# A change to a kernel

A Trainium2 kernel in Tile. Each change is traced through the code before it is run; then its result is given, and at the end why.

## The inputs

From the reference program:

~~~python
D_MODEL = 2048
BATCH = 1
SEQ = 512
DEPTH = 1
CONV_WIDTH = 3
CONV_GROUPS = 8
D_CONV = D_MODEL // 2
HGRN_HEADS = 8
HGRN_DK = 128
HGRN_DV = (D_MODEL // 2) // HGRN_HEADS
D_HGRN_K = HGRN_HEADS * HGRN_DK
D_HGRN_V = HGRN_HEADS * HGRN_DV
CHUNK = 64
D_FF = ((8 * D_MODEL // 3 + 255) // 256) * 256
N_MOD = 6
EPS = 1e-6
SPLITS = (D_CONV, D_CONV, D_CONV, D_HGRN_K, D_HGRN_K, D_HGRN_V, D_HGRN_V, D_MODEL, D_MODEL)
D_IN = sum(SPLITS)
kernel_name = "hybrid_conv_hgrn2_gated_merge_block"
_drawn_inputs = setup_inputs
def setup_inputs(seed: int = 0) -> dict:
    key = jax.random.key(seed)
    ks = jax.random.split(key, 20)
    def nrm(k, shape, fan_in):
        return jax.random.normal(k, shape, jnp.float32) * (fan_in ** -0.5)
    def gain(k, shape):
        return 1.0 + 0.02 * jax.random.normal(k, shape, jnp.float32)
    return {
        "x": jax.random.normal(ks[0], (BATCH, SEQ, D_MODEL), jnp.float32),
        "c": jax.random.normal(ks[1], (BATCH, D_MODEL), jnp.float32),
        "w_ada": nrm(ks[2], (DEPTH, D_MODEL, N_MOD * D_MODEL), D_MODEL) * 0.5,
        "b_ada": 0.02 * jax.random.normal(ks[3], (DEPTH, N_MOD * D_MODEL), jnp.float32),
        "norm_mix_g": gain(ks[4], (DEPTH, D_MODEL)),
        "w_in": nrm(ks[5], (DEPTH, D_MODEL, D_IN), D_MODEL),
        "conv_w": nrm(ks[6], (DEPTH, CONV_WIDTH, D_CONV), CONV_WIDTH),
        "lb_param": jax.random.normal(ks[7], (DEPTH + 1, D_HGRN_K), jnp.float32),
        "gnorm_g": gain(ks[8], (DEPTH, HGRN_DV)),
        "w_conv_out": nrm(ks[9], (DEPTH, D_CONV, D_MODEL), D_CONV),
        "w_hgrn_out": nrm(ks[10], (DEPTH, D_HGRN_V, D_MODEL), D_HGRN_V),
        "w_o": nrm(ks[11], (DEPTH, D_MODEL, D_MODEL), D_MODEL),
        "norm_ffn_g": gain(ks[12], (DEPTH, D_MODEL)),
        "w_ffn_gate": nrm(ks[13], (DEPTH, D_MODEL, D_FF), D_MODEL),
        "w_ffn_up": nrm(ks[14], (DEPTH, D_MODEL, D_FF), D_MODEL),
        "w_ffn_down": nrm(ks[15], (DEPTH, D_FF, D_MODEL), D_FF),
        "norm_final_g": gain(ks[16], (D_MODEL,)),
    }
def setup_inputs(seed=0):
    import zlib
    import numpy as np
    out = dict(_drawn_inputs(seed))
    spreads = {}
    factors = {'norm_mix_g': 7.437,
     'lb_param': 21.726,
     'gnorm_g': 200.0,
     'norm_ffn_g': 64.0,
     'norm_final_g': 24.111}
    for name, (base, spread) in spreads.items():
        noise = np.random.default_rng([zlib.crc32(name.encode()), seed]).standard_normal(out[name].shape)
        drawn = base * np.exp(spread * noise) if base else spread * noise
        out[name] = __import__('jax').numpy.asarray(drawn.astype(out[name].dtype))
    for name, factor in factors.items():
        out[name] = (out[name] * factor).astype(out[name].dtype)
    return out
~~~

## The kernel

This version passes the check below. Parts that the changes do not touch are left out, as marked.

~~~python
import itertools
from contextlib import ExitStack
import concourse.bass as bass
import concourse.tile as tile
from concourse import mybir
from concourse._compat import with_exitstack
F32 = mybir.dt.float32
F32R = mybir.dt.float32r
U32 = mybir.dt.uint32
AF = mybir.ActivationFunctionType
ALU = mybir.AluOpType
P = 128
T = 512
D = 2048
KC = 16
EPS = 1e-6
LEVELS = (32, 16, 8, 4, 2, 1)
NLV = len(LEVELS) + 1
# ... lines 19 to 28 left out
NS = 8
# ... lines 30 to 41 left out
COL_C = 0
COL_B = 16
COL_GM = 112
COL_GF = 128
COL_GL = 144
COL_GN = 160
COL_LB = 161
COL_CW = 177
NCOL = 201
GUARD_T = 2.0 ** -32
# ... lines 52 to 58 stand in the diff
    def nm(s):
        cnt[0] += 1
        return f"{s}{cnt[0]}"
    pp = ctx.enter_context(tc.tile_pool(name="persist", bufs=1, reuse_waits="tile"))
    xpool = ctx.enter_context(tc.tile_pool(name="xact", bufs=8, reuse_waits="tile"))
    s1 = ctx.enter_context(ExitStack())
    r1 = ctx.enter_context(ExitStack())
    opool = r1.enter_context(tc.tile_pool(name="acto", bufs=8, side="right", reuse_waits="tile"))
    rc = r1.enter_context(ExitStack())
    cp = rc.enter_context(tc.tile_pool(name="const", bufs=1, side="right", reuse_waits="tile"))
    wmp = rc.enter_context(tc.tile_pool(name="wmod", bufs=2, side="right", reuse_waits="tile"))
    hpool = s1.enter_context(tc.tile_pool(name="acth", bufs=16, reuse_waits="tile"))
    sump = s1.enter_context(tc.tile_pool(name="sums", bufs=1, reuse_waits="tile"))
    rawp = s1.enter_context(tc.tile_pool(name="wraw", bufs=3, reuse_waits="tile"))
    wp = s1.enter_context(tc.tile_pool(name="wts", bufs=3, reuse_waits="tile"))
    s1w = s1.enter_context(ExitStack())
    def work_pool(stack):
        return stack.enter_context(tc.tile_pool(name=nm("actb"), bufs=5, reuse_waits="tile"))
    bpool = work_pool(s1w)
    sums_ = {"t": sump.tile([P, T], F32, name="accs")}
    pools = {"x": xpool, "b": bpool, "o": opool, "h": hpool}
    def psum_pools(stack, *kinds):
        return [stack.enter_context(tc.tile_pool(name=f"{k}ps{nm('')}", bufs=n, space=bass.MemoryType.PSUM, reuse_waits="tile"))
                for k, n in kinds]
    ps1 = ctx.enter_context(ExitStack())
    psp = {}
    psp["aux"], psp["mm"] = psum_pools(ps1, ("aux", 2), ("mm", 3))
    def act(dt=F32, shape=(P, 2, T), g="b"):
        return pools[g].tile(list(shape), dt, tag="act" + g, name=nm(g))
    def aux(shape=(P, T)):
        return psp["aux"].tile(list(shape), F32, tag="aux", name=nm("x"))
    def mmt(shape=(P, 2, T)):
        return psp["mm"].tile(list(shape), F32, tag="mm", name=nm("m"))
    V, S, G, TE = nc.vector, nc.scalar, nc.gpsimd, nc.tensor
    cfs = cp.tile([P, 512 + 64 * NLV], F32, name="cfs")
# ... lines 94 to 110 stand in the diff
        return t.rearrange("p a b -> p (a b)")
    wlist = []
    wstate = {"dma": 0, "prep": 0, "use": 0, "raw": {}, "hl": {}}
    def w_pair(shape):
        return [wp.tile(list(shape), F32R, tag=t, name=nm(t)) for t in ("hi", "lo")]
    def w_dma():
        i = wstate["dma"]
        if i >= len(wlist):
            return
        raw = rawp.tile([P, 1024], F32, tag="raw", name=nm("wr"))
# ... lines 121 to 124 left out
    def w_prep():
# ... lines 126 to 130 left out
        raw = wstate["raw"].pop(i)
        hi, lo = w_pair((P, 4, 256))
        nw = wlist[i].shape[-1]
        S.copy(flat(hi)[:, 0:nw], raw[:, 0:nw])
        V.tensor_tensor(flat(lo)[:, 0:nw], raw[:, 0:nw], flat(hi)[:, 0:nw].bitcast(F32), op=ALU.subtract)
        wstate["hl"][i] = (hi, lo)
        wstate["prep"] = i + 1
    def next_w(look=LOOK):
        i = wstate["use"]
        while wstate["prep"] <= min(i + look, len(wlist) - 1):
            w_prep()
        while wstate["dma"] <= min(i + look + 1, len(wlist) - 1):
            w_dma()
        wstate["use"] = i + 1
        return wstate["hl"].pop(i)
    background = []
    slow = {"gen": None, "rate": 0.0, "credit": 0.0, "edge": True, "done": 0}
    def slow_step(used=0.0, k=None):
        slow["credit"] = min(max(slow["credit"] + slow["rate"] - used, -6.0), 6.0)
        while slow["gen"] is not None and (slow["credit"] >= MODS_COST or k == "all"):
            slow["credit"] -= MODS_COST
            try:
                next(slow["gen"])
            except StopIteration:
                slow["gen"] = None
    def slow_until(cond):
        while slow["gen"] is not None and not cond():
            try:
                next(slow["gen"])
            except StopIteration:
                slow["gen"] = None
    def bg(n=1):
        used = 0.0
        for _ in range(n):
            while background:
                try:
                    used += next(background[0]) or 0.0
                    break
                except StopIteration:
                    background.pop(0)
# ... lines 171 to 174 left out
    def split(src, g="b"):
        hi, lo = act(F32R, g=g), act(F32R, g=g)
        S.copy(flat(hi), flat(src))
        V.tensor_tensor(flat(lo), flat(src), flat(hi).bitcast(F32), op=ALU.subtract)
        return hi, lo
    def kslice(pairs, kc):
        hi, lo = pairs[kc // 2]
        return hi[:, kc % 2, :], lo[:, kc % 2, :]
    ALL = slice(0, T)
    HALF = (slice(0, T // 2), slice(T // 2, T))
    def mm3(ps, w, kc, n, a, first, last, tok=ALL):
        hi, lo = w
        ah, al = a[0][:, tok], a[1][:, tok]
        wh = hi[:, kc, n * P:(n + 1) * P]
        wl = lo[:, kc, n * P:(n + 1) * P]
        TE.matmul(ps, wh, ah, start=first, stop=False)
        TE.matmul(ps, wh, al, start=False, stop=False)
        TE.matmul(ps, wl, ah, start=False, stop=last)
    def proj(pairs, nkq, k0=0, nbg=1):
        ps = mmt()
        for kq in range(nkq):
            w = next_w()
            for kc in range(4):
                a = kslice(pairs, k0 + kq * 4 + kc)
                for n in range(2):
                    mm3(ps[:, n, :], w, kc, n, a, kq == 0 and kc == 0, kq == nkq - 1 and kc == 3)
            bg(nbg)
        return ps
    def proj_tok(pairs, tok, hook):
        ps = mmt()
        for kq in range(4):
            w = next_w()
            for kc in range(4):
                a = kslice(pairs, kq * 4 + kc)
                for n in range(2):
                    mm3(ps[:, n, tok], w, kc, n, a, kq == 0 and kc == 0, kq == 3 and kc == 3, tok)
            hook()
        return ps
    def rstd(ps, n, t, tok=ALL):
        S.activation(t[:, tok], ps, AF.Sqrt, bias=epsc, scale=1.0 / n)
        V.reciprocal(t[:, tok], t[:, tok])
        return t
    def bc2(a):
        return a.unsqueeze(1).to_broadcast([P, 2, T])
    def winblk(j):
        return [win[j, kq] for kq in range(4)]
    panels = [[24], [20, 4, 8], [24, 20, 4, 8], [24, 20, 4, 8], [24, 20, 4, 8]]
    for n in range(KC):
        g = n // 4
        wlist.append(wst[n][:, 0:512 if g else 768])
        if g and n % 4 < len(panels[g]):
            wlist.append(win[panels[g][n % 4], g - 1])
    wlist.extend(win[b, 3] for b in panels[4])
    for hp in range(4):
        if hp:
            wlist.extend(winblk(12 + hp) + winblk(16 + hp) + winblk(24 + hp) + winblk(20 + hp))
        for j in CONV[hp]:
# ... lines 232 to 241 stand in the diff
    ms = aux()
    accx = None
    for j in range(8):
        xp = act(g="x")
        nc.sync.dma_start(xp, xt[j])
        sq = act()
        S.activation(flat(sq), flat(xp), AF.Square)
        if j % 2 and j < A1:
            V.tensor_tensor(flat(sq), flat(accx), flat(sq), op=ALU.add)
        accx = sq
        if j >= A1 or j % 2:
# ... lines 253 to 289 stand in the diff
        hi, lo = w
        for kc in range(4):
            ah, al = kslice(h, kq * 4 + kc)
            f, l = first and kc == 0, last and kc == 3
            for t in range(4):
                ts_ = slice(t * P, (t + 1) * P)
                TE.matmul(ps[:, t, :], ah[:, ts_], hi[:, kc, :], start=f and t % 2 == 0, stop=False, skip_group_check=True)
                TE.matmul(ps[:, t, :], al[:, ts_], hi[:, kc, :], start=False, stop=False, skip_group_check=True)
                TE.matmul(ps[:, t, :], ah[:, ts_], lo[:, kc, :], start=False, stop=l, skip_group_check=True)
    def part_add(b, ps):
        if b not in part:
            part[b] = act(F32, (P, 4, 256) if b == 20 else (P, 2, T))
            S.copy(flat(part[b]), flat(ps))
        else:
            V.tensor_tensor(flat(part[b]), flat(part[b]), flat(ps), op=ALU.add)
    def panel(b, kq):
        w = next_w(1)
        if b == 20:
            ps = mmt((P, 4, 256))
            v_block(ps, w, kq, True, True)
        else:
            ps = mmt()
            for kc in range(4):
                a = kslice(h, kq * 4 + kc)
                for m in range(2):
# ... lines 315 to 328 stand in the diff
            part_add(24, pg)
        if g and n % 4 < len(panels[g]):
# ... lines 331 to 336 stand in the diff
    V.tensor_tensor(lt, col[:, COL_LB:COL_LB + 8], col[:, COL_LB + 8:COL_LB + 16], op=ALU.max)
    V.tensor_tensor(lbc[:, 8:16], col[:, COL_LB:COL_LB + 8], lt, op=ALU.subtract)
    V.tensor_tensor(lbc[:, 16:24], col[:, COL_LB + 8:COL_LB + 16], lt, op=ALU.subtract)
    S.activation(lbc[:, 8:24], lbc[:, 8:24], AF.Exp)
    V.tensor_tensor(lbc[:, 24:32], lbc[:, 8:16], lbc[:, 16:24], op=ALU.add)
    V.reciprocal(lbc[:, 32:40], lbc[:, 24:32])
    lbv = lbc[:, 40:48]
    olb = lbc[:, 48:56]
    V.tensor_tensor(lbv, lbc[:, 8:16], lbc[:, 32:40], op=ALU.mult)
    V.tensor_scalar(olb, lbv, -1.0, 1.0, op0=ALU.mult, op1=ALU.add)
    def vproj():
        ps = mmt((P, 4, 256))
        for kq in range(4):
            v_block(ps, next_w(), kq, kq == 0, kq == 3)
            bg()
        return ps
    def evac_qfg(hp, pq, pf, pg):
        E = act(g="x")
        S.activation(flat(E), flat(pf), AF.Exp, scale=-1.0)
        q = act(g="x")
        S.activation(flat(q), flat(pq), AF.Silu)
        sg = act(g="x")
        S.activation(flat(sg), flat(pg), AF.Silu)
        return q, E, sg
    def evac_v(ps):
        v = act(F32, (P, 4, 256), g="x")
        S.copy(flat(v), flat(ps))
# ... lines 364 to 371 left out
    def core(hp, q, E, sg, v):
# ... lines 373 to 382 left out
        V.tensor_scalar(flat(a), flat(f), GUARD_T, GUARD_A, op0=ALU.is_lt, op1=ALU.mult)
        lf = act()
        V.scalar_tensor_tensor(flat(lf), flat(a), 1.0, flat(f), op0=ALU.add, op1=ALU.mult)
        S.activation(flat(lf), flat(lf), AF.Ln)
        V.scalar_tensor_tensor(flat(lf), flat(a), GUARD_C, flat(lf), op0=ALU.mult, op1=ALU.add)
# ... lines 388 to 394 left out
        for li in range(0, NLV, 2):
            xs = []
            for lv in range(li, min(li + 2, NLV)):
# ... lines 398 to 402 left out
                X = act()
# ... lines 404 to 415 left out
            for e in range(2):
                sp = aux((P, 2, 4, 64))
                for i, (xa, xb) in enumerate(xs):
                    for c in range(8):
                        pr = 64 * (c % 2)
# ... lines 421 to 443 left out
        V.tensor_tensor(flat(EA), flat(EA), flat(q), op=ALU.mult)
        V.tensor_tensor(flat(EB), flat(EB), flat(k), op=ALU.mult)
# ... lines 446 to 459 left out
        for e in range(2):
            tp = aux((P, 3, P))
            for c in range(3):
                TE.transpose(tp[:, c, :], EB[:, e, c * P:(c + 1) * P], ident)
            S.copy(kT[:, e, :, :], tp)
        yield 0.2
        for e in range(2):
            kvp = aux((P, 3, P))
            for c in range(3):
                TE.matmul(kvp[:, c, :], kT[:, e, c, :], v[:, c, e * P:(e + 1) * P], start=True, stop=True)
# ... lines 470 to 475 left out
        for e in range(2):
            op = aux((P, 4, P))
            for c in range(4):
                TE.matmul(op[:, c, :], v[:, c, e * P:(e + 1) * P], smat[:, e, c, :], start=True, stop=(c == 0))
                if c:
                    TE.matmul(op[:, c, :], st[:, e, c - 1, :], EA[:, e, c * P:(c + 1) * P], start=False, stop=True)
# ... lines 482 to 486 left out
        for e in range(2):
            mp = aux()
            TE.matmul(mp, ones, sq[:, e, :], start=True, stop=True)
            r = rstd(mp, P, rr[:, e, :])
            V.scalar_tensor_tensor(ot[:, e, :], ot[:, e, :], col[:, COL_GN:COL_GN + 1], r, op0=ALU.mult, op1=ALU.mult)
            yield 4.5
        V.tensor_tensor(flat(ot), flat(ot), flat(sg), op=ALU.mult)
        nc.sync.dma_start(o_dram[hp], ot)
        yield 2.3
    o_dram = [nc.dram_tensor(f"o_scratch_{j}", (P, 2, T), F32).ap() for j in range(4)]
    a_dram = [nc.dram_tensor(f"a_scratch_{j}", (P, 2, T), F32).ap() for j in range(8)]
    u_dram = [nc.dram_tensor(f"u_scratch_{j}", (P, 2, T), F32).ap() for j in range(4)]
    def conv(j):
# ... lines 500 to 502 left out
        else:
            ps = proj(h, 4, nbg=CNBG[j])
            ac = act()
            S.copy(flat(ac), flat(ps))
            ps = proj(h, 4, nbg=CNBG[j])
            V.tensor_tensor(flat(ac), flat(ac), flat(ps), op=ALU.mult)
        y = act()
        for e in range(2):
            cw = [col[:, COL_CW + 8 * t + 2 * j + e:COL_CW + 8 * t + 2 * j + e + 1] for t in range(3)]
            V.tensor_scalar(y[:, e, :], ac[:, e, :], cw[2], None, op0=ALU.mult)
            for t in (1, 0):
                d = 2 - t
                V.scalar_tensor_tensor(y[:, e, d:T], ac[:, e, 0:T - d], cw[t], y[:, e, d:T], op0=ALU.mult, op1=ALU.add)
        ps = proj(h, 4, nbg=CNBG[j])
        V.tensor_tensor(flat(y), flat(y), flat(ps), op=ALU.mult)
# ... lines 518 to 551 stand in the diff
        V.tensor_tensor(modc[:, 64:80], modc[:, 64:80], col[:, COL_GF:COL_GF + 16], op=ALU.mult)
    H = T // 2
    opd = {}
    pend = []
    def pstep():
        while pend:
            try:
                next(pend[0])
                return
            except StopIteration:
                pend.pop(0)
# ... lines 563 to 565 left out
    def m3(ps, wh, wl, ah, al, first, last):
        TE.matmul(ps, wh, ah, start=first, stop=False, skip_group_check=True)
        TE.matmul(ps, wh, al, start=False, stop=False, skip_group_check=True)
        return TE.matmul(ps, wl, ah, start=False, stop=last, skip_group_check=True)
    def cl_unit(w, j, half, o0, o1, first, last):
        hi, lo = w
        for e in range(2):
            ah, al = opd["cl"](j, e, half)
# ... lines 574 to 576 left out
    def st_pass(strassen, order=range(8)):
        ps = next(psp["st"]).tile([P, 8, H], F32, tag="st", name=nm("st"))
        for i, j in enumerate(order):
            w = opd["next"]()
            if strassen(j):
                hi, lo = w
                for o, a_, b_ in PROD:
                    ah, al = opd["pr"](j, a_)
# ... lines 585 to 591 left out
    def st_evac(ps, c, ns=NS):
        m1 = tmp.tile([P, H], F32, tag="m1", name=nm("e"))
        u3 = opd["u3"]()
        S.copy(m1, ps[:, 0, :])
        V.tensor_tensor(c[:, :, 0:H], ps[:, 1:3, :], m1.unsqueeze(1).to_broadcast([P, 2, H]), op=ALU.add)
        yield
        V.tensor_tensor(u3, ps[:, 3, :], c[:, 1, 0:H], op=ALU.add)
        V.tensor_tensor(c[:, 1, 0:H], ps[:, 5, :], c[:, 1, 0:H], op=ALU.add)
        yield
        V.tensor_tensor(c[:, :, H:T], ps[:, 4:6, :], u3.unsqueeze(1).to_broadcast([P, 2, H]), op=ALU.add)
        yield
        V.tensor_tensor(c[:, 1, 0:H], ps[:, 6, :], c[:, 1, 0:H], op=ALU.add)
        if ns < 8:
            V.tensor_tensor(c[:, 1, H:T], ps[:, 7, :], c[:, 1, H:T], op=ALU.add)
    def quad_s(sm, raw, hi, lo):
# ... lines 607 to 612 left out
        V.tensor_tensor(lo[:, 3:7, :], sm, hi[:, 3:7, :].bitcast(F32), op=ALU.subtract)
    def quad_c(raw, hi, lo):
        S.copy(hi[:, 0:4, :], raw)
        V.tensor_tensor(lo[:, 0:4, :], raw, hi[:, 0:4, :].bitcast(F32), op=ALU.subtract)
    sx = [None] * 8
    def h_blk(j, e, half):
        return tuple(t[:, e, HALF[half]] for t in h[j])
    def h_sums(j, y):
        hh, hl = (t.bitcast(F32) for t in h[j])
        V.tensor_tensor(y[:, 0:2, :], hh[:, :, 0:H], hl[:, :, 0:H], op=ALU.add)
        V.tensor_tensor(y[:, 2:4, :], hh[:, :, H:T], hl[:, :, H:T], op=ALU.add)
        return y
    def h_comb(j, y, ya):
        V.scalar_tensor_tensor(y[:, 3, :], ya, -1.0, y[:, 3, :], op0=ALU.mult, op1=ALU.subtract)
        V.tensor_tensor(y[:, 2, :], y[:, 0, :], ya, op=ALU.subtract)
        V.scalar_tensor_tensor(y[:, 0, :], y[:, 3, :], -1.0, y[:, 0, :], op0=ALU.mult, op1=ALU.subtract)
        V.tensor_tensor(y[:, 1, :], y[:, 1, :], y[:, 0, :], op=ALU.subtract)
    def early_sums():
        for j in range(4):
            y = act(F32, (P, 4, H))
# ... lines 633 to 635 left out
            sx[j] = (act(F32R, (P, 4, H), g="o"), act(F32R, (P, 4, H), g="o"))
            S.copy(flat(sx[j][0]), flat(y))
            V.tensor_tensor(flat(sx[j][1]), flat(y), flat(sx[j][0]).bitcast(F32), op=ALU.subtract)
# ... lines 639 to 642 left out
    slow["gen"] = slow_work()
    slow["rate"] = DVE_BUDGET
    for hp in range(4):
# ... lines 646 to 651 left out
        if hp == 3:
            slow["rate"] = CORE_BUDGET
# ... lines 654 to 656 left out
        background.append(core(hp, *qeg, v))
        for j in CONV[hp]:
            conv(j)
    slow["rate"] = DVE_BUDGET
    m_t = []
    for j in range(GCL):
        ps = proj(h, 4, nbg=2)
        m = act(g="x")
        S.activation(flat(m), flat(ps), AF.Sigmoid)
        m_t.append(m)
        if j == max(GCL - 2, 0):
            slow_until(lambda: slow["edge"] and sx[3] is not None)
            slow["rate"] = -1.0
    NG = 15 - GCL
    def gramp(i):
        return GRAMP[i] if i < len(GRAMP) else 8
    GLAST = (4, 5, 6, 7, 0, 1, 2, 3)
    glist = [(g_, j // 2, j % 2, j < gramp(g_)) for g_ in range(NG) for j in range(8)]
    glist.extend((NG, j // 2, j % 2, j >= 4) for j in GLAST)
    gs = {"dma": 0, "prep": 0, "use": 0, "raw": {}, "hl": {}, "sm": lambda: act(shape=(P, 8, P))[:, 0:4, :]}
    def g_dma():
        i = gs["dma"]
        raw = rawp.tile([P, 1024], F32, tag="raw", name=nm("wr"))
        nc.sync.dma_start(raw, wgt[glist[i][0], glist[i][1]])
# ... lines 681 to 683 left out
    def g_prep():
# ... lines 685 to 687 left out
        _, _, u, strassen = glist[i]
        raw = gs["raw"].pop(i)[:, u, :, :]
# ... lines 690 to 694 left out
        gs["hl"][i] = (hi, lo)
        gs["prep"] = i + 1
    def next_g():
# ... lines 698 to 703 left out
        return gs["hl"].pop(i)
    for _ in range(GPRE):
        g_dma()
    for _ in range(GP2):
# ... lines 708 to 712 left out
    sg = ctx.enter_context(ExitStack())
    gw = sg.enter_context(tc.tile_pool(name="gw", bufs=2, reuse_waits="tile"))
    gs["sm"] = lambda: gw.tile([P, 4, P], F32, tag="sm", name=nm("us"))
    sxp = sg.enter_context(tc.tile_pool(name="sx", bufs=8, side="right", reuse_waits="tile"))
    tmp = sg.enter_context(tc.tile_pool(name="gt", bufs=1, side="right", reuse_waits="tile"))
    psg = ctx.enter_context(ExitStack())
    st2 = [psg.enter_context(tc.tile_pool(name=f"gst{i}", bufs=1, space=bass.MemoryType.PSUM, reuse_waits="tile"))
           for i in range(2)]
    psp["st"] = itertools.cycle(st2[::-1] if NG % 2 == 0 else st2)
    def g_pr(j, a_):
# ... lines 723 to 729 left out
    opd.update(u3=lambda: sums_["t"][:, 0:H], cl=h_blk, pr=g_pr, next=next_g)
    def gc():
        return tmp.tile([P, 2, T], F32, tag="c", name=nm("gc"), bufs=2)
    def late_sums(js):
        for j in js:
            y = tmp.tile([P, 4, H], F32, tag="c", name=nm("gy"), bufs=2)
# ... lines 736 to 738 left out
            sx[j] = [sxp.tile([P, 3, H], F32R, tag="sx", name=nm("sx")) for _ in range(2)]
            for dst, (ph, pl) in ((slice(0, 3), [t for t in sx[j]]),):
                S.copy(ph, y[:, 0:3, :])
                V.tensor_tensor(pl, y[:, 0:3, :], ph.bitcast(F32), op=ALU.subtract)
            ph, pl = h_blk(j, 0, 1)
            S.copy(ph, y[:, 3, :])
            V.tensor_tensor(pl, y[:, 3, :], ph.bitcast(F32), op=ALU.subtract)
# ... lines 746 to 758 left out
    def o_load(hp):
# ... lines 760 to 762 left out
        o_t.append(split(y, "o"))
        yield
    for i in range(NG):
        if GCL + i < 8:
            m_t.append(act(g="x"))
        ps = st_pass(lambda j: j < gramp(i))
        pend.append(late_sums(range(gramp(i), gramp(i + 1))))
        pend.append(g_evac(i, ps, gramp(i)))
    for hp in range(4):
        pend.append(o_load(hp))
    ps = st_pass(lambda j: j >= 4, GLAST)
    pend.append(g_evac(NG, ps, 4))
    wlist[:] = [who[j, kq] for j in range(8) for kq in range(2)] + [wco[j, kq] for j in range(8) for kq in range(2)]
    wlist.extend(wo[j, kq] for j in list(range(8)) + list(range(WFULL, 8)) for kq in range(4))
    wstate.update(dma=0, prep=0, use=0)
    for _ in range(WPRE):
        w_prep()
    for _ in range(3):
        w_dma()
    pdrain()
    psg.close()
    sg.close()
    pools["b"] = work_pool(s1)
    wmp = r1.enter_context(tc.tile_pool(name="wmod2", bufs=2, side="right", reuse_waits="tile"))
    ps1 = ctx.enter_context(ExitStack())
    psp["aux"], psp["mm"] = psum_pools(ps1, ("aux", 2), ("mm", 3))
    for j in range(8):
        if j == MLATE:
            slow.update(rate=LATE_BUDGET[0], credit=0.0)
        ps = proj(o_t, 2)
        V.tensor_tensor(flat(m_t[j]), flat(m_t[j]), flat(ps), op=ALU.mult)
    u = []
    for j in range(4):
        y = act()
        nc.sync.dma_start(y, u_dram[j])
        u.append(split(y, "o"))
    mg = []
    slow["rate"] = LATE_BUDGET[1]
    for j in range(8):
# ... lines 802 to 804 left out
        V.tensor_tensor(flat(sga), flat(sga), flat(ps), op=ALU.mult)
        V.tensor_tensor(flat(m_t[j]), flat(m_t[j]), flat(sga), op=ALU.add)
        mg.append(split(m_t[j], "h"))
    slow_until(lambda: slow["done"] >= 1)
    slow["rate"] = LATE_BUDGET[2]
    def evac_x1(j, ps, gcol, tok, sqa=None, last=7):
        xp = x1[j]
        for e in range(2):
            n = gcol + 2 * j + e
            V.scalar_tensor_tensor(xp[:, e, tok], ps[:, e, tok], modc[:, n:n + 1], xp[:, e, tok], op0=ALU.mult, op1=ALU.add)
        if sqa is None:
            return None
        sq = sqa()
        accs = sums_["t"]
        S.activation(sq[:, :, tok], xp[:, :, tok], AF.Square)
        if j == 0:
            V.tensor_tensor(accs[:, tok], sq[:, 0, tok], sq[:, 1, tok], op=ALU.add)
        elif j < last:
            for e in range(2):
                V.tensor_tensor(accs[:, tok], accs[:, tok], sq[:, e, tok], op=ALU.add)
        return sq
    def stats_begin(m, tok):
        TE.matmul(m, ones, sums_["t"][:, tok], start=True, stop=False)
        return m
    def stats_fin(m, sqs, tok):
        for i, sq in enumerate(sqs):
            for n in range(2):
                TE.matmul(m, ones, sq[:, n, tok], start=False, stop=(n == 1 and i == len(sqs) - 1))
        return rstd(m, D, rt, tok)
    x1 = []
    for j in range(8):
        xp = act(g="x")
        nc.sync.dma_start(xp, xt[j])
        x1.append(xp)
# ... lines 839 to 843 left out
    wr2 = r2.enter_context(tc.tile_pool(name="wraw2", bufs=3, side="right", reuse_waits="tile"))
    r3 = ctx.enter_context(ExitStack())
    sap = r3.enter_context(tc.tile_pool(name="sacta", bufs=16, side="right", reuse_waits="tile"))
# ... lines 847 to 853 left out
    for half in range(2):
# ... lines 855 to 885 left out
    def aop(j, e, half):
# ... lines 887 to 895 left out
    def h2_direct(j, half, temp):
# ... lines 897 to 899 left out
        for e in range(2):
# ... lines 901 to 904 left out
            else:
                S.activation(y[:, e, tok], y[:, e, tok], AF.Identity, bias=modc[:, 48 + n:49 + n],
                             scale=modc[:, 64 + n:65 + n])
# ... lines 908 to 937 left out
    wp2 = s2.enter_context(tc.tile_pool(name="wts2", bufs=3, reuse_waits="tile"))
    hcp = s2.enter_context(tc.tile_pool(name="hc", bufs=HCB, reuse_waits="tile"))
    tmp = s2.enter_context(tc.tile_pool(name="evt", bufs=1, reuse_waits="tile"))
    s2s = s2.enter_context(ExitStack())
    sbp = s2s.enter_context(tc.tile_pool(name="sactb", bufs=2 * NS, reuse_waits="tile"))
    clp = s2s.enter_context(tc.tile_pool(name="sactc", bufs=2 * (8 - NS), reuse_waits="tile")) if NS < 8 else None
    for j in range(8):
        sb.append([sbp.tile([P, 5, H], F32R, tag="sb", name=nm("sb")) if j < NS else
                   clp.tile([P, 2, H], F32R, tag="sc", name=nm("sc")) for _ in range(2)])
    def hc(dt=F32, shape=(P, 2, T)):
        return hcp.tile(list(shape), dt, tag="hc", name=nm("hc"))
    def u_prep():
# ... lines 950 to 952 left out
        _, u, kind = ulist[i]
# ... lines 954 to 983 left out
    def next_u():
# ... lines 985 to 1003 left out
    def cl_pass(half, ws=None):
        ps = mmt()
        for j in range(8):
            if ws is None:
                w = next_u()
# ... lines 1009 to 1011 left out
            cl_unit(w, j, half, ps[:, 0, HALF[half]], ps[:, 1, HALF[half]], j == 0, j == 7)
# ... lines 1013 to 1015 left out
    def gate_evac(p, ps, c, ns):
        yield from st_evac(ps, c, ns)
        yield
        S.activation(flat(c), flat(c), AF.Silu)
# ... lines 1020 to 1027 left out
    def hid_split(p, c):
        hi, lo = hc(F32R), hc(F32R)
        S.copy(flat(hi), flat(c))
        yield
        for e in range(2):
            V.tensor_tensor(lo[:, e, :], c[:, e, :], hi[:, e, :].bitcast(F32), op=ALU.subtract)
            hid[p] = (hi, lo)
            yield
    def down(hd, ps):
        for u in range(2):
            hi, lo = next_u()
# ... lines 1039 to 1050 left out
        sqB = evac_x1(7, psB, 32, HALF[1], hc)
        stats_fin(msB, (sqB,), HALF[1])
        yield
        for j in range(8):
            h2_direct(j, 1, hc)
            yield
            yield
    def sums(js):
        for j in js:
            yield from h2_sums(j)
            yield
    opd.update(u3=lambda: tmp.tile([P, H], F32, tag="u3", name=nm("e")), cl=aop, next=next_u, pr=lambda j, a_: tuple(
        t[:, a_ if a_ < 2 else a_ - 2, :] for t in (sa[j] if a_ < 2 else sb[j])))
    pend.append(stats_b())
    cgs = {}
    for half in range(2):
        tok = HALF[half]
        psu = None
        if half == 1:
            psu = cl_pass(1, kept)
        for t, p in passes[:EARLY]:
            if t is wg:
                ps = cl_pass(half)
                if half == 0:
                    cgs[p] = hc()
                S.activation(cgs[p][:, :, tok], ps[:, :, tok], AF.Silu)
            if p == 0 and (t is wg) == (half == 1):
                ps = psu if half == 1 else cl_pass(0)
                V.tensor_tensor(cgs[p][:, :, tok], cgs[p][:, :, tok], ps[:, :, tok], op=ALU.mult)
                if half == 1:
                    pend.append(hid_split(p, cgs.pop(p)))
        pdrain()
        if half == 0:
            pend.append(sums(range(ramp(0))))
    ps1.close()
    ps2 = ctx.enter_context(ExitStack())
    psp["st"] = itertools.repeat(ps2.enter_context(tc.tile_pool(name="stps", bufs=2, space=bass.MemoryType.PSUM, reuse_waits="tile")))
    for i, (t, p) in enumerate(passes[EARLY:]):
        ps = st_pass(lambda j: j < ramp(i))
        pend.append(sums(range(ramp(i), ramp(i + 1))))
        if t is wg:
            cgs[p] = hc()
            pend.append(gate_evac(p, ps, cgs[p], ramp(i)))
        else:
            if p < 21:
                pend.append(up_evac(p, ps, cgs.pop(p), ramp(i)))
        if t is wg and p % 2 == 0 and p:
            hd = [hid.pop(p - 2), hid.pop(p - 1)]
            for j in range(8):
                if j % 2 == 0:
                    dps = next(psp["st"]).tile([P, 4, T], F32, tag="st", name=nm("st"))
                pj = dps[:, 2 * (j % 2):2 * (j % 2) + 2, :]
                down(hd, pj)
                pend.append(ev_x1(j, pj))
# ... lines 1105 to 1107 left out
    us["pool"] = ctx.enter_context(tc.tile_pool(name="tailw", bufs=16, reuse_waits="tile"))
    obp = ctx.enter_context(tc.tile_pool(name="tailo", bufs=3, reuse_waits="tile"))
    def up_last(p, ps, cg):
        c = hc()
        hi, lo = hc(F32R), obp.tile([P, 2, T], F32R, tag="lo", name=nm("lo"), bufs=1)
        hid[p] = (hi, lo)
        def fin(tok):
            V.tensor_tensor(c[:, :, tok], c[:, :, tok], cg[:, :, tok], op=ALU.mult)
            return (S.copy(hi[:, :, tok], c[:, :, tok]),
                    V.tensor_tensor(lo[:, :, tok], c[:, :, tok], hi[:, :, tok].bitcast(F32), op=ALU.subtract))
        m1 = tmp.tile([P, H], F32, tag="m1", name=nm("e"))
        u3 = tmp.tile([P, H], F32, tag="u3", name=nm("e"))
        S.copy(m1, ps[:, 0, :])
        V.tensor_tensor(c[:, :, 0:H], ps[:, 1:3, :], m1.unsqueeze(1).to_broadcast([P, 2, H]), op=ALU.add)
        V.tensor_tensor(u3, ps[:, 3, :], c[:, 1, 0:H], op=ALU.add)
        V.tensor_tensor(c[:, 1, 0:H], ps[:, 5, :], c[:, 1, 0:H], op=ALU.add)
        V.tensor_tensor(c[:, 1, 0:H], ps[:, 6, :], c[:, 1, 0:H], op=ALU.add)
        us["after"] = fin(HALF[0])
        with ExitStack() as order:
            for ins in us["after"]:
                order.enter_context(tc.issue_after(ins.ins))
            V.tensor_tensor(c[:, :, H:T], ps[:, 4:6, :], u3.unsqueeze(1).to_broadcast([P, 2, H]), op=ALU.add)
            if NS < 8:
                V.tensor_tensor(c[:, 1, H:T], ps[:, 7, :], c[:, 1, H:T], op=ALU.add)
            fin(HALF[1])
    sums_["t"] = obp.tile([P, T], F32, tag="accs", name="accs2", bufs=1)
    up_last(21, ps, cgs.pop(21))
    hd = [hid.pop(20), hid.pop(21)]
    def sq_t():
        return obp.tile([P, 2, T], F32, tag="sq", name=nm("sq"))
    def out_half(j):
        return obp.tile([P, 2, H], F32, tag="ob", name=nm("ob"), bufs=14)
    ws = {}
    def tail_w(j, u):
        while (j, u) not in ws:
            ws[torder[len(ws)]] = next_u()
        return ws[j, u]
# ... lines 1145 to 1154 left out
    st = next(psp["st"]).tile([P, 4, T], F32, tag="st", name=nm("st"))
# ... lines 1156 to 1159 left out
    psp["aux"], psp["mm"] = psum_pools(ctx, ("aux", 2), ("mm", 3))
    def tail_stats(sqs, tok):
        stats_fin(stats_begin(aux()[:, tok], tok), sqs, tok)
    def emit_out(j, ob, tok):
        V.tensor_tensor(ob, ob, rt[:, tok].unsqueeze(1).to_broadcast([P, 2, H]), op=ALU.mult)
        nc.sync.dma_start(out[j][:, :, tok], ob)
    done = None
    for tok in HALF:
        outs = []
        for j in range(8):
            if tok is HALF[0] and j < TU:
# ... lines 1171 to 1175 left out
            if j == 1 and done is not None:
                with tc.issue_after(ins.ins):
                    tail_stats(*done)
            sqs = (sqs if j == 7 else ()) + (evac_x1(j, ps, 80, tok, sq_t, 6),)
            ob = out_half(j)
            outs.append(ob)
            for e in range(2):
                n = 2 * j + e
                S.activation(ob[:, e, :], x1[j][:, e, tok], AF.Copy, scale=col[:, COL_GL + n:COL_GL + n + 1])
            if done is not None:
                for k in {2: (0, 1), 3: (2, 3), 4: (4, 5), 5: (6, 7)}.get(j, ()):
                    emit_out(k, done_outs[k], HALF[0])
        done, done_outs = (sqs, tok), outs
    tail_stats(*done)
    for j in range(8):
        emit_out(j, outs[j], HALF[1])
def _layout(inputs):
    import numpy as np
    def colm(v):
        return np.asarray(v).reshape(-1, P).T
    def wtile(w, n=256, k=4):
        K, N = w.shape
        r = w.reshape(K // (P * k), k, P, N // n, n).transpose(3, 0, 2, 1, 4)
        return np.ascontiguousarray(r).reshape(N // n, K // (P * k), P, k * n)
    g = {k: np.asarray(v) for k, v in inputs.items()}
    x = g["x"][0]
    a = {}
    a["xt"] = np.ascontiguousarray(x.T.reshape(8, 2, P, T).transpose(0, 2, 1, 3))
    a["cols"] = np.ascontiguousarray(np.concatenate(
# ... lines 1205 to 1215 stand in the diff
    gq = g["w_in"][0][:, 28 * 256:].reshape(D, 2, 8, 256)
    gq = np.concatenate([gq[:, 1, GCL:], gq[:, 0]], axis=1).reshape(D, -1)
    a["wco"] = wtile(g["w_conv_out"][0])
    a["who"] = wtile(g["w_hgrn_out"][0])
    a["wo"] = wtile(g["w_o"][0])
    for nm_, w in (("wgt", gq), ("wg", g["w_ffn_gate"][0]), ("wu", g["w_ffn_up"][0])):
        n2 = w.shape[1] // 256
        r = w.reshape(4, 2, 2, P, n2, 2, P)
        q = np.empty((n2, 4, P, 2, 4, P), np.float32)
        for b, (e, n) in enumerate(((0, 1), (0, 0), (1, 1), (1, 0))):
            q[:, :, :, :, b, :] = r[:, :, e, :, :, n, :].transpose(3, 0, 2, 1, 4)
        a[nm_] = q.reshape(n2, 4, P, 1024)
    a["wd"] = wtile(g["w_ffn_down"][0])
    cf = np.zeros((P, 768 + 64 * NLV), np.float32)
    cf[:, 0:128] = 1.0
    cf[:, 128:256] = np.eye(P)
    cf[:, 256:768] = (np.arange(T) % 64 != 0).astype(np.float32)[None]
    s = (np.arange(P) % 64)[:, None]
    t = np.arange(64)[None]
    for i, m in enumerate(LEVELS):
        cf[:, 768 + 64 * i:832 + 64 * i] = (s // (2 * m) == t // (2 * m)) & (s % (2 * m) < m) & (t % (2 * m) >= m)
    cf[:, 768 + 64 * (NLV - 1):] = s == t
    a["cf"] = cf
    return a
def kernel(**inputs):
# ... lines 1241 to 1247 left out
    for name, a in _layout(inputs).items():
        a = _np.ascontiguousarray(a)
        arrays[f"in_{name}_dram"] = a
        args.append(nc.dram_tensor(f"in_{name}_dram", a.shape, _mybir.dt.from_np(a.dtype), kind="ExternalInput").ap())
    args.append(nc.dram_tensor("out_0_dram", (8, P, 2, T), F32, kind="ExternalOutput").ap())
    with _tile.TileContext(nc) as tc:
        hybrid_block_kernel(tc, *args)
    r = _run(nc, [arrays], core_ids=[0])
    o = _np.asarray(r.results[0]["out_0_dram"])
    return _np.ascontiguousarray(o.transpose(0, 2, 1, 3).reshape(D, T).T).reshape(1, T, D)
~~~

## The check

Each version is built for the chip and then run in the instruction-level simulator with its race detector on. The run must end, and the outputs must be finite and agree with the reference within bounds. A version can fail by a data race, a semaphore race, a deadlock, NaN or inf, wrong values, a read of memory that it has not written, or a refusal by the build. The simulator fills memory that was never written with NaN and refuses most reads of bytes that still belong to an earlier tile. Tile gives a tile its slot at its first write; tiles of one tag take their slots in the order in which the code first writes them, while other ready work may be reordered; a deadlock over slots is found when the kernel is built.

## Change 1, to the kernel above

~~~diff
--- before.py
+++ after.py
@@ -52,7 +52,7 @@
 GUARD_A = 2.0 ** 64 - 2.0 ** 40
 GUARD_C = -64.0 * 0.6931471805599453 / GUARD_A
 @with_exitstack
-def hybrid_block_kernel(ctx: ExitStack, tc: tile.TileContext, xt, cols, wam, war, wst, win, wco, who, wo, wgt, wg, wu, wd,
+def hybrid_block_kernel(ctx: ExitStack, tc: tile.TileContext, xt, cols, crow, wam, war, wst, win, wco, who, wo, wgt, wg, wu, wd,
                         cf, out):
     nc = tc.nc
     cnt = [0]
@@ -94,17 +94,15 @@
     ident = pp.tile([P, P], F32, name="ident")
     ones = pp.tile([P, P], F32, name="ones")
     col = pp.tile([P, NCOL], F32, name="col")
-    nc.sync.dma_start(col, cols)
-    nc.sync.dma_start(ident, cf[:, 128:256])
     rmask = cfs[:, 0:512]
     cms = cfs[:, 512:512 + 64 * NLV].bitcast(U32).rearrange("p (l j) -> p l j", j=64)
-    csil = pp.tile([P, KC], F32, name="csil")
+    csb = sump.tile([P, D], F32, name="csb")
+    mpart = pp.tile([P, 32], F32, name="mpart")
     modc = pp.tile([P, 96], F32, name="modc")
     lbc = cp.tile([P, 64], F32, name="lbc")
     smat = cp.tile([P, 2, 4, P], F32, name="smat")
     epsc = pp.tile([P, 1], F32, name="epsc")
     rt = pp.tile([P, T], F32, name="rt")
-    rowt = rt
     G.memset(epsc, EPS)
     G.memset(ones, 1.0)
     def flat(t):
@@ -232,10 +230,6 @@
             wlist.extend((winblk(4 + j) + winblk(8 + j) if j else []) + winblk(j))
     for j in range(GCL):
         wlist.extend(winblk(36 + j))
-    S.activation(csil, col[:, COL_C:COL_C + KC], AF.Silu)
-    c32 = act()
-    c32v = flat(c32)[:, 0:KC * 32].rearrange("p (k m) -> p k m", m=32)
-    V.tensor_copy(c32v, csil.unsqueeze(2).to_broadcast([P, KC, 32]))
     if A3:
         S.activation(modc[:, 0:1], epsc, AF.Sqrt)
     xn = []
@@ -253,37 +247,39 @@
             for n in range(2):
                 TE.matmul(ms, ones, sq[:, n, :], start=(j == 1 and n == 0), stop=(j == 7 and n == 1))
         xn.append(xp)
+    nc.sync.dma_start(col, cols)
+    nc.sync.dma_start(csb, crow.to_broadcast([P, D]))
     rs = rstd(ms, D, rt)
-    def mods_mm(n):
-        aps = aux()
-        for kq in range(4):
+    S.activation(csb, csb, AF.Silu)
+    def mod_dot(wt, half, dst):
+        V.scalar_tensor_tensor(flat(wt), flat(wt), 1.0, csb[:, half * 1024:half * 1024 + 1024],
+                               op0=ALU.mult, op1=ALU.mult, accum_out=dst)
+    def mods_dma(n):
+        out_ = []
+        for i in range(4):
             wt = act(g="o")
-            nc.sync.dma_start(flat(wt), wam[n, kq])
-            wv = flat(wt).rearrange("p (k n) -> p k n", k=4)
-            for k in range(4):
-                TE.matmul(aps[32 * k:32 * k + 32, 0:256], c32v[:, kq * 4 + k, :], wv[:, k, :],
-                          start=(kq == 0), stop=(kq == 3), skip_group_check=True)
-        arow = smat[:, n % 2, 0:2, :].rearrange("p a b -> p (a b)")
-        S.copy(arow, aps[:, 0:256])
-        return arow
-    def mods_h(n, arow):
-        tps = aux()
-        for i in range(2):
-            TE.transpose(tps[:, i * P:(i + 1) * P], arow[:, i * P:(i + 1) * P], ident)
-        scol = cp.tile([P, 6], F32, name=nm("scol"), tag="scol", bufs=3)
-        V.tensor_reduce(scol[:, 0:2], tps[:, 0:256].rearrange("p (i q r) -> p i q r", q=4, r=32)[:, :, :, 0],
-                        axis=mybir.AxisListType.X, op=ALU.add)
-        V.tensor_scalar(scol[:, 2:3], scol[:, 0:1], col[:, COL_B + 16 + n:COL_B + 17 + n], 1.0, op0=ALU.add, op1=ALU.add)
-        V.tensor_tensor(scol[:, 3:4], scol[:, 2:3], col[:, COL_GM + n:COL_GM + n + 1], op=ALU.mult)
-        V.tensor_tensor(scol[:, 4:5], scol[:, 1:2], col[:, COL_B + n:COL_B + n + 1], op=ALU.add)
+            nc.sync.dma_start(flat(wt), wam[n, i])
+            out_.append(wt)
+        return out_
+    def mods_h(n):
+        scol = cp.tile([P, 8], F32, name=nm("scol"), tag="scol", bufs=3)
+        for i, wt in enumerate(mtiles.pop(n)):
+            mod_dot(wt, i % 2, scol[:, i:i + 1])
+        V.scalar_tensor_tensor(scol[:, 4:5], scol[:, 0:1], scol[:, 1:2], col[:, COL_B + 16 + n:COL_B + 17 + n],
+                               op0=ALU.add, op1=ALU.add)
+        V.scalar_tensor_tensor(scol[:, 5:6], scol[:, 4:5], 1.0, col[:, COL_GM + n:COL_GM + n + 1], op0=ALU.add, op1=ALU.mult)
+        V.scalar_tensor_tensor(scol[:, 6:7], scol[:, 2:3], scol[:, 3:4], col[:, COL_B + n:COL_B + n + 1],
+                               op0=ALU.add, op1=ALU.add)
         j, e = n // 2, n % 2
         if e == 0:
-            V.tensor_tensor(xn[j], xn[j], bc2(rs), op=ALU.mult)
             h.append((act(F32R, g="h"), act(F32R, g="h")))
         hh, hl = h[j]
-        V.tensor_scalar(xn[j][:, e, :], xn[j][:, e, :], scol[:, 3:4], scol[:, 4:5], op0=ALU.mult, op1=ALU.add)
-        S.copy(hh[:, e, :], xn[j][:, e, :])
-        V.tensor_tensor(hl[:, e, :], xn[j][:, e, :], hh[:, e, :].bitcast(F32), op=ALU.subtract)
+        xe = xn[j][:, e, :]
+        V.scalar_tensor_tensor(xe, xe, scol[:, 5:6], rs, op0=ALU.mult, op1=ALU.mult)
+        S.activation(xe, xe, AF.Identity, bias=scol[:, 6:7], scale=1.0)
+        S.copy(hh[:, e, :], xe)
+        V.tensor_tensor(hl[:, e, :], xe, hh[:, e, :].bitcast(F32), op=ALU.subtract)
+    mtiles = {n: mods_dma(n) for n in range(2)}
     h = []
     part = {}
     def v_block(ps, w, kq, first, last):
@@ -315,14 +311,15 @@
                     mm3(ps[:, m, :], w, kc, m, a, kc == 0, kc == 3)
         part_add(b, ps)
     pq, pf, pg = mmt(), mmt(), mmt()
-    mods_h(0, mods_mm(0))
+    mods_h(0)
     for n in range(KC):
         g = n // 4
         w = [flat(t)[:, 0:512 if g else 768].rearrange("p (a b) -> p a b", b=256) for t in next_w(1)]
-        arow = mods_mm(n + 1) if n + 1 < KC else None
+        if n + 2 < KC:
+            mtiles[n + 2] = mods_dma(n + 2)
         for i, ps in enumerate((pq, pf) if g else (pq, pf, pg)):
-            if i == 1 and arow is not None:
-                mods_h(n + 1, arow)
+            if i == 1 and n + 1 < KC:
+                mods_h(n + 1)
             for m in range(2):
                 mm3(ps[:, m, :], w, i, m, kslice(h, n), n == 0, n == (3 if i == 2 else KC - 1))
         if n == 3:
@@ -331,6 +328,7 @@
             panel(panels[g][n % 4], g - 1)
     for b in panels[4]:
         panel(b, 3)
+    nc.sync.dma_start(ident, cf[:, 128:256])
     nc.sync.dma_start(cfs, cf[:, 256:768 + 64 * NLV])
     G.memset(smat, 0.0)
     lt = lbc[:, 0:8]
@@ -518,34 +516,16 @@
         nc.sync.dma_start(u_dram[j], y)
     def mods():
         for md in range(4):
-            for b in range(4):
-                acc = act(F32, (P, T))
-                slow["edge"] = False
-                for s in range(8):
+            for n in range(KC):
+                for half in range(2):
                     wt = wmp.tile([P, 2, T], F32, tag="wm", name=nm("wm"))
-                    nc.sync.dma_start(flat(wt), war[md * 4 + b, s])
-                    for z in range(2):
-                        kc = 2 * s + z
-                        sc = csil[:, kc:kc + 1]
-                        if kc == 0:
-                            V.tensor_scalar(acc, wt[:, z, :], sc, None, op0=ALU.mult)
-                        else:
-                            V.scalar_tensor_tensor(acc, wt[:, z, :], sc, acc, op0=ALU.mult, op1=ALU.add)
-                    if s < 7:
+                    nc.sync.dma_start(flat(wt), war[md * KC + n, half])
+                    mod_dot(wt, half, mpart[:, KC * half + n:KC * half + n + 1])
+                    if half == 0 or n < KC - 1:
                         yield
-                rp = aux()
-                TE.matmul(rp[32 * b:32 * b + 32, :], ones[:, 0:32], acc, start=True, stop=True)
-                S.copy(rowt[32 * b:32 * b + 32, :], rp[32 * b:32 * b + 32, :])
-                slow["edge"] = True
-                if b < 3:
-                    yield
-            tp = aux((P, 4, P))
-            for j in range(4):
-                TE.transpose(tp[:, j, :], rowt[:, j * P:(j + 1) * P], ident)
             c0 = 32 + 16 * md
-            V.tensor_tensor(modc[:, c0:c0 + 16].rearrange("p (b j) -> p b j", j=4),
-                            tp.rearrange("p j (b r) -> p b j r", r=32)[:, :, :, 0],
-                            col[:, COL_B + c0:COL_B + c0 + 16].rearrange("p (b j) -> p b j", j=4), op=ALU.add)
+            V.tensor_tensor(mpart[:, 0:KC], mpart[:, 0:KC], mpart[:, KC:2 * KC], op=ALU.add)
+            V.tensor_tensor(modc[:, c0:c0 + KC], mpart[:, 0:KC], col[:, COL_B + c0:COL_B + c0 + KC], op=ALU.add)
             slow["done"] = md + 1
             yield
         V.tensor_scalar(modc[:, 64:80], modc[:, 64:80], 1.0, None, op0=ALU.add)
@@ -1205,11 +1185,11 @@
         [colm(g["c"]), colm(g["b_ada"][0]), colm(g["norm_mix_g"][0]), colm(g["norm_ffn_g"][0]),
          colm(g["norm_final_g"]), colm(g["gnorm_g"][0]), colm(g["lb_param"][0]), colm(g["lb_param"][1]),
          colm(g["conv_w"][0])], axis=1))
+    a["crow"] = np.ascontiguousarray(g["c"])
     wa = g["w_ada"][0]
-    sc = wa[:, D:2 * D].reshape(D, KC, P)
-    sh = wa[:, 0:D].reshape(D, KC, P)
-    a["wam"] = wtile(np.concatenate([sc, sh], axis=2).reshape(D, 2 * D))
-    a["war"] = wtile(wa[:, 2 * D:], n=T, k=2)
+    wt = wa.T.reshape(6, KC, P, 2, 1024).transpose(0, 1, 3, 2, 4)
+    a["wam"] = np.ascontiguousarray(np.concatenate([wt[1], wt[0]], axis=1))
+    a["war"] = np.ascontiguousarray(wt[2:]).reshape(4 * KC, 2, P, 1024)
     wi = g["w_in"][0].reshape(KC, P, 44, 256)
     a["wst"] = np.ascontiguousarray(wi[:, :, [12, 16, 24]]).reshape(KC, P, 768)
     a["win"] = wtile(g["w_in"][0])
~~~

### Trace

1. Hunks in order.
- Signature: adds `crow` after `cols`.
- Setup: the `col` and `ident` DMAs leave the top. `csil` (64 B) and `rowt` go. `csb` `[P, D]` F32 enters `sump`, `mpart` `[P, 32]` enters `pp`.
- `csil`/`c32` production is removed.
- `col` and `csb` loads, a Silu, `mod_dot`, `mods_dma` and a new `mods_h` arrive; `scol` becomes `[P, 8]`. No `aux` bank is used there any more.
- Streaming loop: `mtiles` are prefetched two ahead (tag `acto`, 8 slots).
- `ident` is loaded after the panels.
- `mods()`: 16 x 2 dots per md into `mpart`; `slow["edge"]` is no longer written.
- `_layout`: `crow`, and new `wam` and `war`.

2. Arguments. The dict order becomes xt, cols, crow, wam, which matches the signature. `g["c"]` is (1, 2048), so `crow.to_broadcast([P, D])` repeats one row. A DMA source may repeat. Each partition receives 8192 B.

3. Layout. `wa.T` is (12288, 2048). After reshape and transpose, `wt` is (6, 16, 2, 128, 1024). `wt[1]` (scale) and `wt[0]` (shift), joined on axis 1, give (16, 4, 128, 1024). `wam[n, 0..1]` is scale halves 0 and 1, `wam[n, 2..3]` the shift halves. `mod_dot(wt, i % 2, ...)` takes `csb` 0:1024 or 1024:2048, as required. `war` is (64, 2, 128, 1024): md=0, n=0 reads row 0; md=2, n=5 reads row 37; md=3, n=15 reads row 63. All are in bounds, and group 2+md is right.

4. Arithmetic of `mods_h`. Column 4 is s0 + s1 + b_scale, with bias index `COL_B + 16 + n`. Column 5 is (that + 1) x norm gain. Column 6 is the shift with `COL_B + n`. Then `xe` x column 5 x `rs`, and Identity adds column 6. The old order, rs first, gives the same value up to rounding. All vector operands start at partition 0, so the different-quadrant case does not arise. Does `accum_out` sum the products? The Trainium skill describes an accumulator output but does not define this builder's reduction for the form. A sum is what the code needs; this stays a small uncertainty.

5. Who writes `col`, `csb` and `ident` before their readers? `nc.sync.dma_start(col, cols)` now stands before the first `mods_h(0)`, and the former early reader, `csil`, is gone. `S.activation(csb, csb, AF.Silu)` follows its DMA in program order and precedes each dot. `ident` is read by `TE.transpose` in `core`, traced after the panels. These are data dependencies that Tile turns into waits. Omitted lines that may name `csil` cannot be inspected.

6. Could the `acto` ring deadlock? n=0 and n=1 fill 8 slots. `mods_h(0)` consumes four. Trip n=0 loads tiles 2 into them, then runs `mods_h(1)`. Trip n=1 loads tiles 3 into the slots of tile 1. Trip n=7 loads 9 after `mods_h(7)` was traced on trip 6. Trip n=13 loads 15, and trip n=14 runs `mods_h(15)`. A slot's last reader always precedes its new DMA in the code. A dot needs only its DMA and `csb`, so no cycle forms. `scol` has 3 slots, each finished within its `mods_h`.

7. `rt`. It holds `rs` through `mods_h(15)`. The old `mods()` wrote `rowt`, the same tile; the new one writes `mpart`. Later `rstd(m, D, rt, tok)` is ordered after those readers.

8. `mods()` loop. md=0, n=0: half 0 writes `mpart[0]`, half 1 writes `mpart[16]`. n=7 writes 7 and 23. n=15 writes 15 and 31. Half 1 of n=15 does not yield, then the fold and the final yield follow: 31 + 1 = 32 steps. The old count was 4 x 8 = 32 as well. md=1 overwrites `mpart[0]` after the fold has read it, on tracked bytes. `slow["edge"]` stays True. It used to keep `acc` from straddling a closing pool; `mods()` holds no work-pool tile across a yield now. `csb` lives in `sump`, and `sums_["t"]` from that same pool is still used by `evac_x1`, so the pool outlasts the first phase.

9. Space: `csb` costs 8 KiB in a large stack. The pools open together in phase one come to, per partition:
- persist: ident 512, ones 512, col 804, mpart 128, modc 384, epsc 4, rt 2048 = 4392
- xact 8 x 4096 = 32768; acto 8 x 4096 = 32768
- const: cfs 960 x 4 = 3840, lbc 256, smat 2048, scol 3 x 32 = 96, total 6240
- wmod 2 x 4096 = 8192; acth 16 x 4096 = 65536
- sums: accs 2048 + csb 8192 = 10240
- wraw 3 x 4096 = 12288; wts 3 x (4096 + 4096) = 24576
- actb 5 x 4096 = 20480

Running: 4392, 37160, 69928, 76168, 84360, 149896, 160136, 172424, 197000, 217480 B.

10. The Trainium skill's SBUF page gives 224 KiB less 16 KiB of DMA-descriptor scratch, about 208 KiB or 212992 B. Against that, 217480 B is 4488 B over. Does this count disagree with the passing code? The old total removes 8192 for `csb`, swaps `mpart` for `csil` (64 less) and shrinks `scol` by 24: 209200 B, which is 3792 B inside. The count and the passing version agree, and omitted tiles could only add.

11. The gates phase as a cross-check, with const, wmod and actb taken as closed (those lines are left out): persist 4392, xact 32768, acto 32768, acth 65536, wraw 12288, wts 24576, `gw` 2 x 2048 = 4096, `sx` 8 x 3072 = 24576, `gt` 2 x 4096 + 1024 = 9216, and sums 2048 before against 10240 after. Before, with `csil` in place of `mpart`: 212200 B, 792 B inside the limit. After: 220456 B, 7464 B over. The old code fits 208 KiB almost exactly here, which supports that figure as the real budget.

12. Could these tiles share storage? `csb` and `accs` have distinct names in a pool with bufs=1, as `cfs`, `lbc` and `smat` do in `cp`, so both are live. `acto` and `wmod` are on the right side but open alongside the left stack. The removed `c32` used an `actb` slot that still exists, so it frees nothing. Whether the omitted lines of `kernel` shrink the DMA scratch cannot be seen.

13. Weighing. Layout, indices, slot order and first writes all close. The open places are the `accum_out` reduction and space. The 8 KiB of `csb` pushes two phases beyond 208 KiB, and allocation failure comes at build, ahead of any execution. The forecast is a refusal for lack of SBUF, with the reserve's exact size as the main doubt.

Verdict before the run: the build refuses it (chance of passing: 24 in 100).

### Result

The version was refused by the build.

~~~text
ValueError: Not enough space for pool "actb1" with 20 kb per partition, max_allocated=0 in MemoryType.SB. There was 13.21875 kb per partition left
  Pool allocated at kernel.py:76
  line 1234, in kernel: hybrid_block_kernel(tc, *args)
~~~

## Trying a fix

Steps 9 and 10 found this. `actb1` is the work pool `actb`: it asks for 20 KiB, and 13.21875 KiB are left, so 6944 B are missing. The repair gives the 8 KiB `csb` the lifetime of `wmp`, and one fewer `wraw` and first `wmod` slot.

~~~diff
--- before.py
+++ after.py
@@ -67,8 +67,8 @@
     rc = r1.enter_context(ExitStack())
     cp = rc.enter_context(tc.tile_pool(name="const", bufs=1, side="right", reuse_waits="tile"))
-    wmp = rc.enter_context(tc.tile_pool(name="wmod", bufs=2, side="right", reuse_waits="tile"))
+    wmp = rc.enter_context(tc.tile_pool(name="wmod", bufs=1, side="right", reuse_waits="tile"))
     hpool = s1.enter_context(tc.tile_pool(name="acth", bufs=16, reuse_waits="tile"))
     sump = s1.enter_context(tc.tile_pool(name="sums", bufs=1, reuse_waits="tile"))
-    rawp = s1.enter_context(tc.tile_pool(name="wraw", bufs=3, reuse_waits="tile"))
+    rawp = s1.enter_context(tc.tile_pool(name="wraw", bufs=2, reuse_waits="tile"))
     wp = s1.enter_context(tc.tile_pool(name="wts", bufs=3, reuse_waits="tile"))
     s1w = s1.enter_context(ExitStack())
@@ -97,5 +97,5 @@
     rmask = cfs[:, 0:512]
     cms = cfs[:, 512:512 + 64 * NLV].bitcast(U32).rearrange("p (l j) -> p l j", j=64)
-    csb = sump.tile([P, D], F32, name="csb")
+    csb = wmp.tile([P, D], F32, tag="csb", name="csb", bufs=1)
     mpart = pp.tile([P, 32], F32, name="mpart")
     modc = pp.tile([P, 96], F32, name="modc")
@@ -765,4 +765,7 @@
     pools["b"] = work_pool(s1)
     wmp = r1.enter_context(tc.tile_pool(name="wmod2", bufs=2, side="right", reuse_waits="tile"))
+    csb = wmp.tile([P, D], F32, tag="csb", name="csb2", bufs=1)
+    nc.sync.dma_start(csb, crow.to_broadcast([P, D]))
+    S.activation(csb, csb, AF.Silu)
     ps1 = ctx.enter_context(ExitStack())
     psp["aux"], psp["mm"] = psum_pools(ps1, ("aux", 2), ("mm", 3))
~~~

The two slots give back 8192 B where 6944 are missing, leaving 1248 B. During the gates `csb` is likely closed with `wmod`, so that phase falls below its old total; `wmod2` reloads it. Each `wmod` tile is finished within one step of `mods`. Risks are the shorter `wraw` ring under unseen prefetch counts, an unseen use of `csb` or `wmp`, and the `accum_out` sum that no run has yet tested. Chance of passing: 72 in 100.

The patched version passed the check.

The patched version passed, though it was not run on a chip. The pass confirms that the layout fits and that the simulator accepts the `accum_out` form; neither smaller ring was tested alone. The patch cures the fault and keeps the change. It gives up one `wraw` slot for as long as that pool is open and the second slot of the first `wmod` pool, so in the first phase each weight DMA in `mods` waits for the previous dot. The closing of `wmod` before the gates is an inference, since those lines are left out.

## Why change 1 failed

The deciding rule is in the message: a pool needs its full size when it is laid out, beside all pools open with it. Before the change the first phase held no `csb`, and that room protected `actb`. The removals could not pay for the new tile: `csil` is smaller than `mpart`, and `c32` sat in an `actb` slot, so dropping it freed no pool space.

On a chip. The build refuses this version, so no program exists and nothing reaches a chip.

The trace in hindsight. Steps 9 and 10 decided it, on the right cause. Step 9 is false on one term: `smat` is `[P, 2, 4, P]` F32, 2 x 4 x 128 x 4 = 4096 B, not 2048 B. That makes `const` 8288 B and the total 219528 B, not 217480 B. Step 10, "4488 B over", is false: the message gives 20480 - 13536 = 6944 B. With `smat` corrected the count is 6536 B over. The 199048 B before `actb` plus 13536 B left make 212584 B, so 408 B of the assumed 212992 B lie in padding, unprinted tiles or a larger reserve; the prints do not say which. The old margin "3792 B inside" was likewise 13536 + 8192 + 64 + 24 - 20480 = 1336 B, padding aside. Step 11's totals rest on left-out pool closings, and the message names only the first-phase pool, so step 13's "two phases" is confirmed for one. The doubt on `accum_out` in step 4 is settled for the simulator: the patched version keeps that form and passes.

To carry over. When a change adds a tile or enlarges a pool in a kernel whose SBUF pools are nearly full, add up all pools open together in bytes, and credit a removed tile only if its pool or slot really shrinks.
